# A change to a kernel

A Trainium2 kernel in raw Bass. Each change is traced through the code before it is run; then its result is given, and at the end why.

## The inputs

From the reference program:

~~~python
D_MODEL = 1024
BATCH = 1
SEQ = 256
DEPTH = 2
MOBA_HEADS = 8
HEAD_DIM = D_MODEL // MOBA_HEADS
ROT_DIM = HEAD_DIM // 4
ROPE_THETA = 500000.0
MOBA_BLOCK = 256
MOBA_TOPK = 3
MOBA_Q_CHUNK = 32
DSA_HEADS = 8
DSA_KV_HEADS = 2
DSA_TOPK_MAX = 256
DSA_Q_CHUNK = 128
IDX_HEADS = 8
IDX_DIM = 64
IDX_ROT_DIM = IDX_DIM // 4
D_FF = -(-8 * D_MODEL // (3 * 256)) * 256
MOBA_W = MOBA_HEADS * HEAD_DIM
DSA_QW = DSA_HEADS * HEAD_DIM
DSA_KVW = DSA_KV_HEADS * HEAD_DIM
IDX_QW = IDX_HEADS * IDX_DIM
IN_SIZES = (MOBA_W, MOBA_W, MOBA_W, DSA_QW, DSA_KVW, DSA_KVW, IDX_QW, IDX_DIM, IDX_HEADS, D_MODEL, D_MODEL)
N_IN = 3 * MOBA_W + DSA_QW + 2 * DSA_KVW + IDX_QW + IDX_DIM + IDX_HEADS + 2 * D_MODEL
N_MOD = 6
NORM_EPS = 1e-6
NEG_INF = -1e30
kernel_name = "hybrid_moba_dsa_gated_block"
_drawn_inputs = setup_inputs
def setup_inputs(seed: int = 0) -> dict:
    key = jax.random.key(seed)
    ks = jax.random.split(key, 16)
    f32 = jnp.float32
    x = jax.random.normal(ks[0], (BATCH, SEQ, D_MODEL), f32)
    c = jax.random.normal(ks[1], (BATCH, D_MODEL), f32)
    offset = jax.random.randint(ks[2], (BATCH, 1), 0, 4096, dtype=jnp.int32)
    positions = (offset + jnp.arange(SEQ, dtype=jnp.int32)[None, :]).astype(jnp.int32)
    def nrm(k, shape, fan_in):
        return jax.random.normal(k, shape, f32) * (fan_in ** -0.5)
    def gain(k):
        return 1.0 + 0.05 * jax.random.normal(k, (DEPTH, D_MODEL), f32)
    return {
        "x": x,
        "c": c,
        "positions": positions,
        "w_ada": nrm(ks[3], (DEPTH, D_MODEL, N_MOD * D_MODEL), D_MODEL),
        "b_ada": 0.01 * jax.random.normal(ks[4], (DEPTH, N_MOD * D_MODEL), f32),
        "g_pre_mix": gain(ks[5]),
        "g_post_mix": gain(ks[6]),
        "w_in": nrm(ks[7], (DEPTH, D_MODEL, N_IN), D_MODEL),
        "w_out": nrm(ks[8], (DEPTH, D_MODEL, D_MODEL), D_MODEL),
        "g_pre_ffn": gain(ks[9]),
        "g_post_ffn": gain(ks[10]),
        "w_gate": nrm(ks[11], (DEPTH, D_MODEL, D_FF), D_MODEL),
        "w_up": nrm(ks[12], (DEPTH, D_MODEL, D_FF), D_MODEL),
        "w_down": nrm(ks[13], (DEPTH, D_FF, D_MODEL), D_FF),
    }
def setup_inputs(seed=0):
    import zlib
    import numpy as np
    out = dict(_drawn_inputs(seed))
    spreads = {}
    factors = {}
    for name, (base, spread) in spreads.items():
        noise = np.random.default_rng([zlib.crc32(name.encode()), seed]).standard_normal(out[name].shape)
        drawn = base * np.exp(spread * noise) if base else spread * noise
        out[name] = __import__('jax').numpy.asarray(drawn.astype(out[name].dtype))
    for name, factor in factors.items():
        out[name] = (out[name] * factor).astype(out[name].dtype)
    return out
~~~

## The kernel

This version passes the check below. Parts that the changes do not touch are left out, as marked.

~~~python
from contextlib import ExitStack
import numpy as np
import concourse.bass as bass
from concourse import mybir
P = 128
D = 1024
SEQ = 256
DEPTH = 2
TT = SEQ // P
KT = D // P
DH = 128
HALF = DH // 4 // 2
IH, IDH = 8, 64
IHALF = IDH // 4 // 2
FF = 2816
N_TOP = SEQ // 4
THETA = 500000.0
EPS = 1e-6
# ... lines 19 to 26 left out
N_CHUNK = 15
# ... lines 28 to 30 left out
N_FF = FF // 256
# ... lines 32 to 34 left out
RAW, RING = 3, 5
# ... lines 36 to 50 left out
def down_unit(j):
    return FFN_UNIT + (3 * j + 4 if j < N_FF - 1 else 3 * j + 2)
# ... lines 53 to 78 left out
    return (1, 1, 1, 1, 1, 1, 1, 1, 0, 0, 0), (9,)
def up_splits(j):
# ... lines 81 to 92 stand in the diff
HEADS = len(ATTENDED)
def hybrid_decoder_trunk(nc, x_in, c_in, pos_in, const_in, w_ada, b_ada, gains, w_stream, out):
    with ExitStack() as ctx:
        def sb(name, shape, dt=F32):
            return ctx.enter_context(nc.sbuf_tensor(name, shape, dt))
        def sem(name):
            return ctx.enter_context(nc.semaphore(name))
        ps = ctx.enter_context(nc.psum_tensor("ps", [P, 8, 512], F32))
        QKT, SCO, PTB, OUT = 4, 5, 6, 7
# ... lines 102 to 108 left out
        mixed = sb("mixed", [P, TT, D])
        scale_t = sb("scale_t", [P, D])
        shift_t = sb("shift_t", [P, D])
        gate_t = sb("gate_t", [P, D])
        acc = sb("acc", [P, D])
# ... lines 114 to 120 stand in the diff
        region = sb("region", [P, 4 * SEQ])
        qiT = region[:, :].rearrange("p (b n) -> p b n", b=4)
# ... lines 123 to 130 left out
        ffn_s = relu[:, :, 0:256]
        score = sb("score", [P, 3 * P])
        keep = sb("keep", [P, 3 * P])
        ffn_m = sb("ffn_m", [P, TT, 256])
        m_hi = sb("m_hi", [P, 2, 2, SEQ], F32R)
        m_lo = sb("m_lo", [P, 2, 2, SEQ], F32R)
# ... lines 137 to 149 left out
        icos_t = sb("icos_t", [P, TT, 2 * IHALF])
        isin_t = sb("isin_t", [P, TT, 2 * IHALF])
# ... lines 152 to 158 stand in the diff
        rsum = sb("rsum", [P, 2, TT])
        rinv = sb("rinv", [P, TT])
# ... lines 161 to 163 left out
        s_raw = [sem(f"raw_landed{i}") for i in range(RAW)]
# ... lines 165 to 172 left out
        s_shift = sem("shift_table")
# ... lines 174 to 177 left out
        s_rstd = sem("rstd_ready")
        s_own_rstd = sem("own_rstd_ready")
# ... lines 180 to 182 left out
        s_pj = sem("pj_copied")
# ... lines 184 to 189 left out
        s_sq = sem("squares_summed")
        s_silu = sem("silu_done")
# ... lines 192 to 198 left out
        s_xup = sem("x_updated")
        s_final = sem("half_result_ready")
        s_m = sem("m_ready")
# ... lines 202 to 207 stand in the diff
        s_used = sem("unit_used")
        s_iT = sem("index_turned")
        s_qT = sem("qk_turned")
        s_logit = sem("index_logits")
# ... lines 212 to 214 left out
        s_turn = sem("act_turned")
        s_y = sem("sublayer_out")
        s_up = sem("up_projected")
        s_adasum = sem("modulation_summed")
        s_fed = sem("shift_piece_used")
        N_MM, N_ROPE, N_QT, N_TURN, N_SPLIT = 2 * N_CHUNK, N_CHUNK, N_CHUNK - 2, 12 + 2 * N_FF, 12 + 2 * N_FF
# ... lines 221 to 223 left out
        def piece_at(n):
            if n < ADA_RING:
                return start_at[n], s_ada[n], 16
# ... lines 227 to 233 stand in the diff
        def is_head(c):
            return FIRST_HEAD <= c < N_CHUNK
# ... lines 236 to 241 left out
            return vhead(c, 1 if is_pair(c) else 0)
# ... lines 243 to 255 stand in the diff
        def wait_rstd(eng, n):
            if n in OWN_NORMS:
                eng.wait_ge(s_own_rstd, OWN_NORMS.index(n) + 1)
            else:
                eng.wait_ge(s_rstd, POOL_NORMS.index(n) + 1)
        def wait_multiplied(eng, U):
            l, u = U // UNITS, U % UNITS
# ... lines 263 to 273 stand in the diff
        block = ctx.enter_context(nc.Block())
        @block.sync
        def _(sp):
            pieces = [0]
            def load_unit(l, u):
# ... lines 279 to 281 left out
                if U >= RAW:
                    sp.wait_ge(s_lo, U - RAW + 1)
                n = unit_cols(U % UNITS)
                sp.dma_start(raw[:, U % RAW, 0:n], w_stream[U // UNITS, U % UNITS, :, 0:n]).then_inc(s_raw[U % RAW], 16)
            def load_pieces(count):
                for _ in range(count):
                    n = START_ORDER[pieces[0]] if pieces[0] < START else pieces[0]
                    l, part = MADE[n // KT]
                    dst, landed, _ = piece_at(n)
# ... lines 291 to 336 left out
        def _(pool):
            links = [0]
            def link(ins):
                ins.then_inc(s_pool, 1)
                links[0] += 1
                pool.wait_ge(s_pool, links[0])
# ... lines 343 to 352 left out
            def finish(n, i, l, which):
                reduce(n, i)
                pool.dma_start(tables[i][:, :], gains[which, l:l + 1, :].broadcast_to([P, D])).then_inc(s_gain, 16)
            def finish_shift(n, done):
                reduce(n, 2)
                nc.gpsimd.tensor_copy(shift_t[:, :], acc[:, :]).then_inc(s_shift, 1)
                pool.wait_ge(s_shift, done)
            def wait_norm_used(n):
                l, mid, of, t = NORMS[n]
                if of == "y":
                    pool.wait_ge(s_xup, 4 * l + (0 if mid else 2) + t + 1)
                else:
                    pool.wait_ge(s_h, 8 * l + (4 if mid else 8) + 2 * t + 2)
# ... lines 366 to 376 stand in the diff
            pool.wait_ge(s_const, 32)
            link(nc.gpsimd.tensor_copy(posf[:, :], pos[:, :]))
# ... lines 379 to 407 left out
            for l in range(DEPTH):
# ... lines 409 to 422 left out
                more = l + 1 < DEPTH
                pool.wait_ge(s_xup, 4 * l + 2)
# ... lines 425 to 430 left out
                if more:
                    pool.wait_ge(s_table, 2 + 4 * l + 3)
# ... lines 433 to 440 stand in the diff
                U = l * UNITS + u
                if U >= DEPTH * UNITS:
                    return
                n = unit_cols(U % UNITS)
                act.wait_ge(s_raw[U % RAW], 16 * (U // RAW + 1))
                if U >= RING:
# ... lines 447 to 456 stand in the diff
                    return
                dst = pj[:, c % 3, t, :]
                if c == 1:
                    nc.scalar.activation(dst[:, HALF_QI:2 * HALF_QI], src[:, 0:HALF_QI], ACT.Copy).then_inc(s_pj, 1)
# ... lines 461 to 478 left out
            def softmax_exp(l, v):
# ... lines 480 to 485 left out
                nc.scalar.activation(prob[:, 0:P], sx[:, 0:P], ACT.Exp, bias=nmax[:, v % 2, 0:1], scale=-1.0,
                                     accum_out=rsum[:, v % 2, 0:1])
# ... lines 488 to 520 left out
            def h_hi(l, kind, t):
                for i in range(2):
                    act_hi(l, kind, 2 * t + i, t_hi[:, 4 * i:4 * i + 4, t * P:(t + 1) * P],
                           ps[:, PTB + i, :].rearrange("p (k n) -> p k n", k=4))
            def mix_hi(l, i):
                act_hi(l, "mix", i, m_hi[:, i % 2, :, :], ps[:, QKT, :].rearrange("p (k n) -> p k n", k=2))
            def m_hi_split(l, j, t):
                if j > 1:
                    wait_multiplied(act, l * UNITS + down_unit(j - 2))
                act_hi(l, "m", 2 * j + t, m_hi[:, j % 2, :, t * P:(t + 1) * P],
# ... lines 531 to 575 stand in the diff
                    if s - 1 < N_CHUNK:
                        copy_chunk(l, s - 1, 1)
# ... lines 578 to 597 left out
                    if s >= N_CHUNK:
# ... lines 599 to 608 stand in the diff
                    if j == 1:
                        m_hi_split(l, 0, 1)
                    for t in range(TT):
# ... lines 612 to 628 stand in the diff
            def link(ins):
                ins.then_inc(s_dve, 1)
                links[0] += 1
                dve.wait_ge(s_dve, links[0])
            def split_lo(l, u):
                U = l * UNITS + u
                if U >= DEPTH * UNITS:
                    return
                n = unit_cols(U % UNITS)
                dve.wait_ge(s_hi, U + 1)
                nc.vector.tensor_tensor(w_lo[:, U % RING, 0:n], raw[:, U % RAW, 0:n],
                                        w_hi[:, U % RING, 0:n].bitcast(F32), ALU.subtract).then_inc(s_lo, 1)
            pieces = [0]
            def add_pieces(many):
                for _ in range(many):
# ... lines 644 to 649 left out
                    src, landed, count = piece_at(n)
# ... lines 651 to 656 left out
            def first_scale(half):
                cols = slice(512 * half, 512 * half + 512)
# ... lines 659 to 666 left out
            def rotate(src, dst, heads, width, cos, sin, done):
                half = width // 2
                a = rope_a[:, 0:TT * heads * width].rearrange("p (t h w) -> p t h w", t=TT, h=heads)
                b = rope_b[:, 0:TT * heads * width].rearrange("p (t h w) -> p t h w", t=TT, h=heads)
                for t in range(TT):
# ... lines 672 to 674 left out
                    ins = nc.vector.tensor_tensor(b[:, t], src[:, t], sn, ALU.mult)
                link(ins)
                for t in range(TT):
# ... lines 678 to 682 left out
                    ins = nc.vector.tensor_tensor(x2, a1[:, :, half:], b1[:, :, 0:half], ALU.add)
                ins.then_inc(s_roped, 1)
                dve.wait_ge(s_roped, done)
            def rope(l, c):
# ... lines 687 to 693 stand in the diff
                    link(nc.vector.tensor_copy(kid[:, :, 1, :], kiw[:, :, 0:IDH]))
                    src = kiw[:, :, 0:2 * IHALF].rearrange("p t (h w) -> p t h w", h=1)
                    dst = [(kid[:, t, :, 0:IHALF], kid[:, t, :, IHALF:2 * IHALF]) for t in range(TT)]
# ... lines 697 to 719 left out
            def gate_head(l, c, b):
# ... lines 721 to 729 left out
                for t in range(TT):
                    dst = gtmp[:, t, :] if merge else mixed[:, t, cols]
                    ins = nc.vector.scalar_tensor_tensor(out=dst, in0=ps[:, OUT, t * P:(t + 1) * P],
                                                         scalar=rinv[:, t:t + 1], in1=gates[:, t, :],
                                                         op0=ALU.mult, op1=ALU.mult)
                if merge:
                    link(ins)
                    ins = nc.vector.tensor_tensor(mixed[:, :, cols], mixed[:, :, cols], gtmp, ALU.add)
                ins.then_inc(s_gated, 1)
                dve.wait_ge(s_gated, l * HEADS + v + 1)
            def add_index(l, i):
                dve.wait_ge(s_relu, 4 * l + i + 1)
                for b in range(2):
                    for t, cols in enumerate((slice(0, P), slice(P, 3 * P))):
                        first = i == 0 and b == 0
                        ins = nc.vector.scalar_tensor_tensor(
# ... lines 746 to 761 left out
            def act_lo(l, kind, i, dst, src, hi):
                dve.wait_ge(s_act_hi, l * N_SPLIT + turn_no(kind, i))
                nc.vector.tensor_tensor(dst, src, hi.bitcast(F32), ALU.subtract).then_inc(s_act_lo, 1)
            def h_lo(l, kind, t):
                for i in range(2):
                    at = (slice(None), slice(4 * i, 4 * i + 4), slice(t * P, (t + 1) * P))
                    act_lo(l, kind, 2 * t + i, t_lo[at], ps[:, PTB + i, :].rearrange("p (k n) -> p k n", k=4), t_hi[at])
            def mix_lo(l, i):
                at = (slice(None), i % 2, slice(None), slice(None))
                act_lo(l, "mix", i, m_lo[at], ps[:, QKT, :].rearrange("p (k n) -> p k n", k=2), m_hi[at])
            def m_lo_split(l, j, t):
# ... lines 773 to 799 stand in the diff
                dve.wait_ge(s_dve, made[t])
# ... lines 801 to 831 stand in the diff
            for k in range(KT):
# ... lines 833 to 840 left out
            dve.wait_ge(s_table, 2)
            for t in range(TT):
                scaled(t)
            dve.wait_ge(s_fed, KT)
            normed(-1, False, 0)
            split_lo(0, 0)
            split_lo(0, 1)
            h_lo(0, "h1", 0)
# ... lines 849 to 857 stand in the diff
                        mask_scores(l, vhead(s - 2))
# ... lines 859 to 894 left out
                gate_head(l, c, 0)
# ... lines 896 to 903 stand in the diff
                        split_lo(l, u)
                    add_pieces(max(many - 2, 0))
                    if j == 1:
                        m_lo_split(l, 0, 1)
                    for t in range(TT):
# ... lines 909 to 919 stand in the diff
                    if j:
                        m_lo_split(l, j, 1)
                    split_lo(l, behind[1])
# ... lines 923 to 936 stand in the diff
                if c < 2:
                    if l:
# ... lines 939 to 948 stand in the diff
                        pe.wait_ge(s_act_lo, l * N_SPLIT + turn_no("h1", 2 * t + k // 4))
                    U = l * UNITS + units[k // per]
                    if t == 0 and k % per == 0:
                        pe.wait_ge(s_lo, U + 1)
                    a = (k % per) * cols
                    ins = product(ps[:, bank, 0:cols], t_hi[:, k, t * P:(t + 1) * P], t_lo[:, k, t * P:(t + 1) * P],
# ... lines 955 to 961 stand in the diff
                U = l * UNITS + u
                pe.wait_ge(s_lo, U + 1)
                for n in range(2):
                    for k in range(2):
                        a = k * D + n * 512
# ... lines 967 to 977 stand in the diff
                    ins = nc.tensor.transpose(dst[:, i * P:(i + 1) * P], blk, ident)
                ins.then_inc(signal, 1)
            def turn_h(l, kind, t):
                for i in range(2):
# ... lines 982 to 988 stand in the diff
                for i, bank in enumerate((QKT, PTB)):
                    turn(ps[:, bank, :], [pj[:, 1, t, (2 * i + j) * P:(2 * i + j + 1) * P]
# ... lines 991 to 1000 left out
            def index_logits(l, i):
                pe.wait_ge(s_iqk, 3 * l + 3)
                if i:
                    pe.wait_ge(s_relu, 4 * l + i)
                for b, bank in enumerate((SCO, OUT)):
                    rows = slice(IDH * b, IDH * (b + 1))
                    for t in range(TT):
                        ins = nc.tensor.matmul(ps[:, bank, t * P:(2 * t + 1) * P],
                                               qiT[rows, i, t * P:(t + 1) * P], kiT[rows, 0:(t + 1) * P],
                                               start=True, stop=True)
                ins.then_inc(s_logit, 1)
# ... lines 1012 to 1049 left out
            def first_modulation():
                pe.wait_ge(s_wide, 1)
                for k in range(KT):
                    n = KT + k
                    src, landed, count = piece_at(n)
# ... lines 1055 to 1070 left out
            def turn_mixed(l, i):
                pe.wait_ge(s_gated, l * HEADS + 1 + max(v for v, (_, h) in enumerate(ATTENDED) if h // 2 == i))
                if i < 2:
                    pe.wait_ge(s_qkT, l * N_QT + N_QT - 1 + i)
                if i:
                    pe.wait_ge(s_act_lo, l * N_SPLIT + turn_no("mix", i - 1))
                turn(ps[:, QKT, :],
                     [mixed[:, t, (2 * i + k) * P:(2 * i + k + 1) * P] for k in range(2) for t in range(TT)], s_turn)
# ... lines 1079 to 1085 stand in the diff
                    pe.wait_ge(s_m, 2 * (l * N_FF + j - 1) + t + 1)
                for k in range(KT):
                    if j == 0 and k % 4 == 0:
                        pe.wait_ge(s_act_lo, l * N_SPLIT + turn_no("h2", 2 * t + k // 4))
                    U = l * UNITS + up_unit(j) + k // 4
                    if t == 0 and k % 4 == 0:
                        pe.wait_ge(s_lo, U + 1)
                    a = (k % 4) * 512
                    ins = product(ps[:, QKT + t, :], t_hi[:, k, t * P:(t + 1) * P], t_lo[:, k, t * P:(t + 1) * P],
                                  w_hi[:, U % RING, a:a + 512], w_lo[:, U % RING, a:a + 512], k == 0, k == KT - 1)
                    if t == 1 and k == 3:
                        ins.then_inc(s_used, 1)
                    if between and k == TURN_AT:
                        between()
                ins.then_inc(s_up, 1)
            def turn_m(l, j, t):
# ... lines 1102 to 1112 stand in the diff
                if l:
                    fill(SCO, t_hi[:, 0, 0:P], t_hi[:, 0:2, :], 2 * SEQ, FFN_FILL)
                turn_h(l, "h1", 0)
                if l:
                    fill(SCO, m_hi[:, 0, 0, 0:P], m_hi[:, 0, :, :], 2 * SEQ, TURN_FILL)
# ... lines 1118 to 1133 stand in the diff
                        weigh_values(l, s - 3, 1)
                    if is_head(s - 2):
# ... lines 1136 to 1162 left out
                turn_h(l, "h2", 0)
                fill(SCO, m_hi[:, 0, 0, 0:P], m_hi[:, 0, :, :], 2 * SEQ, TURN_FILL)
# ... lines 1165 to 1171 stand in the diff
                    up(l, j, 1)
# ... lines 1173 to 1183 stand in the diff
    f = lambda a: np.asarray(a)
    w_in, w_out, w_gate, w_up, w_down = map(f, (w_in, w_out, w_gate, w_up, w_down))
# ... lines 1186 to 1236 left out
~~~

## The check

Each version is built for the chip and then run in the instruction-level simulator with its race detector on. The run must end, and the outputs must be finite and agree with the reference within bounds. A version can fail by a data race, a semaphore race, a deadlock, NaN or inf, wrong values, a read of memory that it has not written, or a refusal by the build. The simulator fills memory that was never written with NaN and refuses most reads of bytes that still belong to an earlier tile.

## Change 1, to the kernel above

~~~diff
--- before.py
+++ after.py
@@ -81,12 +81,15 @@
     ahead = [OUT_UNIT + 2 + RING, OUT_UNIT + 3 + RING] if j == 0 else [down_unit(j - 2) + RING] if j > 1 else []
     return ahead, [up_unit(j) + RING, up_unit(j) + 1 + RING]
 START_FILL = (5, 5, 18, 11, 0, 8, 0, 4)
-MIXER_FILL, FFN_FILL, TURN_FILL = 16, 23, 4
+MIXER_FILL, FFN_FILL, TURN_FILL = 16, 4, 4
 TURN_AT = 7
 NORMS = [(-1, False, "x", t) for t in range(TT)] + [n for l in range(DEPTH) for n in (
     (l, mid, of, t) for mid in (True, False) for t in range(TT) for of in ("yx" if mid or l + 1 < DEPTH else "y"))]
-OWN_NORMS = [n for n, (l, _, of, t) in enumerate(NORMS) if l >= 0 and of == "x"]
+OWN_NORMS = [n for n, (l, mid, of, t) in enumerate(NORMS)
+             if l >= 0 and (of == "x" or t == 0 or not mid and l + 1 == DEPTH)]
 POOL_NORMS = [n for n in range(len(NORMS)) if n not in OWN_NORMS]
+def squares(n, half=1):
+    return sum(2 if of == "y" else 1 for _, _, of, _ in NORMS[:n]) + (half + 1 if NORMS[n][2] == "y" else 1)
 def last_norm(n):
     return max((m for m in range(n) if NORMS[m][3] == NORMS[n][3]), default=None)
 ATTENDED = [(dsa, h + b) for dsa, h in HEAD_CHUNKS for b in range(1 + dsa)]
@@ -114,7 +117,7 @@
         tables = (gate_t, scale_t, shift_t)
         pj = sb("pj", [P, 3, TT, 512])
         hbuf = pj[:, :, :, :].rearrange("p b t n -> p b (t n)")
-        junk = hbuf[:, 2, :]
+        junk = mixed[:, 0, :]
         kiw = sb("kiw", [P, TT, SMALL])
         kid = sb("kid", [P, TT, 2, IDH])
         kiT = sb("kiT", [P, SEQ])
@@ -152,7 +155,7 @@
         wis = sb("wis", [P, TT, IH])
         gtmp = kiT[:, :].rearrange("p (t n) -> p t n", t=TT)
         max8 = sb("max8", [P, 2, 8])
-        ssq = sb("ssq", [P, TT])
+        ssq = sb("ssq", [P, TT, 2])
         rstd = sb("rstd", [P, TT])
         rms = sb("rms", [P, TT, 2])
         nmax = sb("nmax", [P, 2, TT])
@@ -202,6 +205,7 @@
         s_adause = sem("ada_used")
         s_table = sem("table_made")
         s_dve = sem("dve_chain")
+        s_scaled = sem("x_scaled_on_pool")
         s_ones = sem("ones_set")
         s_wide = sem("wide_c_made")
         s_mm = sem("projected")
@@ -227,7 +231,9 @@
             if n < START - ADA_RING:
                 return start_at[n], s_pro[n - ADA_RING], 16
             return ada[:, n % ADA_RING, :], s_ada[n % ADA_RING], 16 * (2 + (n - START + ADA_RING) // ADA_RING)
-        def mm_no(c, t):
+        def mm_no(l, c, t):
+            if l and c < 3:
+                return 3 * t + c + 1
             return 2 * t + c + 1 if c < 2 else 2 * c + t + 1
         def turn_no(kind, i):
             return {"h1": 0, "mix": 4, "h2": 8, "m": 12}[kind] + i + 1
@@ -243,13 +249,23 @@
         used_units = ([chunk_units(c)[0] for c in range(N_CHUNK) if c != 1] + [OUT_UNIT + i for i in range(KT // 2 - 1)]
                       + sorted([up_unit(j) for j in range(N_FF)] + [down_unit(j) for j in range(N_FF - 1)]))
         N_USED = len(used_units)
-        def inverse_rms(engine, link, t, done):
+        def y_no(l, mid, t, half=1):
+            return 2 * (4 * l + (0 if mid else 2) + t) + half + 1
+        def inverse_rms(engine, link, n, done):
+            _, _, of, t = NORMS[n]
             u, y, e = rms[:, t, 0:1], rstd[:, t:t + 1], rms[:, t, 1:2]
-            link(engine.tensor_scalar(u, ssq[:, t:t + 1], EPS, 0.5, ALU.add, ALU.mult))
+            if of == "y":
+                link(engine.tensor_scalar(u, ssq[:, t, 0:1], ssq[:, t, 1:2], EPS / 2, ALU.add, ALU.add))
+            else:
+                link(engine.tensor_scalar(u, ssq[:, t, 0:1], EPS / 2, None, ALU.add))
             link(engine.tensor_scalar(y.bitcast(I32), u.bitcast(I32), -0.5, RSQRT_BITS, ALU.mult, ALU.add))
             for step in range(NEWTON):
-                link(engine.tensor_scalar(e, y, u, y, ALU.mult, ALU.mult))
-                ins = engine.tensor_scalar(y, e, 1.5, y, ALU.subtract, ALU.mult)
+                if engine is nc.vector:
+                    link(engine.scalar_tensor_tensor(out=e, in0=y, scalar=u, in1=y, op0=ALU.mult, op1=ALU.mult))
+                    ins = engine.scalar_tensor_tensor(out=y, in0=e, scalar=1.5, in1=y, op0=ALU.subtract, op1=ALU.mult)
+                else:
+                    link(engine.tensor_scalar(e, y, u, y, ALU.mult, ALU.mult))
+                    ins = engine.tensor_scalar(y, e, 1.5, y, ALU.subtract, ALU.mult)
                 if step < NEWTON - 1:
                     link(ins)
             ins.then_inc(done, 1)
@@ -263,11 +279,11 @@
             if u in used_units:
                 eng.wait_ge(s_used, l * N_USED + used_units.index(u) + 1)
             elif u < OUT_UNIT:
-                eng.wait_ge(s_mm, l * N_MM + mm_no(u // 2, 1))
+                eng.wait_ge(s_mm, l * N_MM + mm_no(l, u // 2, 1))
             elif u == FFN_UNIT - 1:
-                eng.wait_ge(s_y, 4 * l + 2)
+                eng.wait_ge(s_y, y_no(l, True, 1))
             elif u == UNITS - 1:
-                eng.wait_ge(s_y, 4 * l + 4)
+                eng.wait_ge(s_y, y_no(l, False, 1))
             else:
                 j = [up_unit(j) + 1 for j in range(N_FF)].index(u)
                 eng.wait_ge(s_up, 2 * (l * N_FF + j) + 2)
@@ -366,11 +382,10 @@
             def norm(n):
                 if n in OWN_NORMS:
                     return
-                t = NORMS[n][3]
-                pool.wait_ge(s_sq, n + 1)
+                pool.wait_ge(s_sq, squares(n))
                 if n > 1:
                     wait_norm_used(last_norm(n))
-                inverse_rms(nc.gpsimd, link, t, s_rstd)
+                inverse_rms(nc.gpsimd, link, n, s_rstd)
             seed(acc, 0, SC1, s_bias0[0])
             seed(gate_t, 0, SH1, s_bias0[1])
             pool.dma_start(scale_t[:, :], gains[0, 0:1, :].broadcast_to([P, D])).then_inc(s_gain0, 16)
@@ -433,8 +448,13 @@
                     finish(n + 4, 1, l + 1, 0)
                     pool.wait_ge(s_table, 2 + 4 * l + 4)
                     finish_shift(n + 5, 2 * l + 2)
-                for i in range(6 + 8 * l, min(10 + 8 * l, len(NORMS))):
-                    norm(i)
+                if more:
+                    pool.wait_ge(s_table, 2 + 4 * l + 4)
+                    for t in range(TT):
+                        norm(NORMS.index((l, False, "y", t)))
+                        pool.wait_ge(s_xup, 4 * l + 2 + t + 1)
+                        nc.gpsimd.tensor_tensor(hbuf[:, 2 * t, :], x[:, t, :], scale_t[:, :],
+                                                ALU.mult).then_inc(s_scaled, 1)
         @block.scalar
         def _(act):
             def split_hi(l, u):
@@ -447,10 +467,8 @@
                     wait_multiplied(act, U - RING)
                 nc.scalar.activation(w_hi[:, U % RING, 0:n], raw[:, U % RAW, 0:n], ACT.Copy).then_inc(s_hi, 1)
             def copy_chunk(l, c, t):
-                act.wait_ge(s_mm, l * N_MM + mm_no(c, t))
+                act.wait_ge(s_mm, l * N_MM + mm_no(l, c, t))
                 src = ps[:, (c % 2) + 2 * t, :]
-                if c < 2:
-                    act.wait_ge(s_turn, l * N_TURN + turn_no("h1", 3))
                 if c == 0:
                     nc.scalar.activation(kiw[:, t, :], src[:, 0:SMALL], ACT.Copy)
                     nc.scalar.activation(pj[:, 1, t, 0:HALF_QI], src[:, SMALL:FIRST_COLS[0]], ACT.Copy).then_inc(s_pj, 1)
@@ -531,45 +549,76 @@
                        ps[:, PTB + t, 0:256].rearrange("p (k n) -> p k n", k=2))
             def sum_squares(n):
                 l, mid, of, t = NORMS[n]
-                count = 4 * l + (0 if mid else 2) + t + 1
-                if of == "y":
-                    act.wait_ge(s_y, count)
-                elif l < 0:
+                if l < 0:
                     act.wait_ge(s_x, 16)
-                else:
-                    act.wait_ge(s_xup, count)
+                elif of == "x":
+                    act.wait_ge(s_xup, 4 * l + (0 if mid else 2) + t + 1)
                 if n > 1:
                     wait_rstd(act, last_norm(n))
                 if n:
-                    act.wait_ge(s_sq, n)
-                src = x[:, t, :] if of == "x" else ps[:, 2 * t:2 * t + 2, :].rearrange("p b n -> p (b n)")
+                    act.wait_ge(s_sq, squares(n - 1))
                 dst = junk if l >= 0 else ps[:, 0:2, :].rearrange("p b n -> p (b n)")
-                nc.scalar.activation(dst, src, ACT.Square, scale=float(D) ** -0.5,
-                                     accum_out=ssq[:, t:t + 1]).then_inc(s_sq, 1)
-            def border(l, mid):
-                to, kind = (l, "h2") if mid else (l + 1, "h1")
-                own = [n for n, norm in enumerate(NORMS) if norm[:2] == (l, mid)]
-                for n in own:
-                    if l >= 0 and NORMS[n][2:] == ("x", 1):
-                        h_hi(to, kind, 0)
-                    sum_squares(n)
-                if l >= 0 and to < DEPTH:
-                    h_hi(to, kind, 1)
+                if of == "x":
+                    nc.scalar.activation(dst, x[:, t, :], ACT.Square, scale=(2.0 * D) ** -0.5,
+                                         accum_out=ssq[:, t, 0:1]).then_inc(s_sq, 1)
+                    return
+                for half in range(2):
+                    act.wait_ge(s_y, y_no(l, mid, t, half))
+                    nc.scalar.activation(dst[:, 512 * half:512 * half + 512], ps[:, 2 * t + half, :], ACT.Square,
+                                         scale=(2.0 * D) ** -0.5, accum_out=ssq[:, t, half:half + 1]).then_inc(s_sq, 1)
+            def middle(l):
+                sum_squares(NORMS.index((l, True, "y", 0)))
+                sum_squares(NORMS.index((l, True, "x", 0)))
+                sum_squares(NORMS.index((l, True, "y", 1)))
+                h_hi(l, "h2", 0)
+                sum_squares(NORMS.index((l, True, "x", 1)))
+                h_hi(l, "h2", 1)
             act.wait_ge(s_c, 16)
             nc.scalar.activation(cs[:, :], cT[:, :], ACT.Silu).then_inc(s_cs, 1)
             act.wait_ge(s_ang, 1)
             nc.scalar.activation(ang[:, 4:6], ang[:, 2:4], ACT.Sin).then_inc(s_sin, 1)
-            border(-1, False)
+            for t in range(TT):
+                sum_squares(t)
             for u in range(RAW - 1):
                 split_hi(0, u)
             h_hi(0, "h1", 0)
             split_hi(0, RAW - 1)
             h_hi(0, "h1", 1)
+            def silu(l, j, t):
+                n = l * N_FF + j
+                act.wait_ge(s_up, 2 * n + t + 1)
+                if n:
+                    act.wait_ge(s_m, 2 * n + t - 1)
+                nc.scalar.activation(ffn_s[:, t, :], ps[:, QKT + t, 0:256], ACT.Silu).then_inc(s_silu, 1)
+            def last_block(l):
+                j, more = N_FF - 1, l + 1 < DEPTH
+                ahead, behind = up_splits(j)
+                split_hi(l, ahead[0])
+                silu(l, j, 0)
+                m_hi_split(l, j, 0)
+                sum_squares(NORMS.index((l, False, "y", 0)))
+                split_hi(l, behind[0])
+                if more:
+                    sum_squares(NORMS.index((l, False, "x", 0)))
+                silu(l, j, 1)
+                m_hi_split(l, j, 1)
+                split_hi(l, behind[1])
+                if more:
+                    h_hi(l + 1, "h1", 0)
+                sum_squares(NORMS.index((l, False, "y", 1)))
+                if more:
+                    split_hi(l + 1, RAW)
+                    split_hi(l + 1, RAW + 1)
+                    copy_chunk(l + 1, 0, 0)
+                    sum_squares(NORMS.index((l, False, "x", 1)))
+                    copy_chunk(l + 1, 1, 0)
+                    h_hi(l + 1, "h1", 1)
+                    copy_chunk(l + 1, 2, 0)
+            copy_chunk(0, 0, 0)
+            for u in range(RAW, RING):
+                split_hi(0, u)
+            copy_chunk(0, 1, 0)
             for l in range(DEPTH):
-                copy_chunk(l, 0, 0)
-                for u in range(RAW, RING):
-                    split_hi(l, u)
-                copy_chunk(l, 1, 0)
                 for s in range(2, N_CHUNK + 3):
                     if s == 2:
                         copy_chunk(l, 0, 1)
@@ -599,10 +648,10 @@
                         split_hi(l, SPLITS[s][-1])
                     if s in (3, 4):
                         rectify(l, 2 * (s - 3) + 1)
-                    if s < N_CHUNK:
+                    if s < N_CHUNK and (s > 2 or l == 0):
                         copy_chunk(l, s, 0)
-                border(l, True)
-                for j in range(N_FF):
+                middle(l)
+                for j in range(N_FF - 1):
                     ahead, behind = up_splits(j)
                     for u in ahead[:1]:
                         split_hi(l, u)
@@ -612,17 +661,13 @@
                         if t:
                             for u in ahead[1:]:
                                 split_hi(l, u)
-                        act.wait_ge(s_up, 2 * (l * N_FF + j) + t + 1)
-                        n = l * N_FF + j
-                        if n:
-                            act.wait_ge(s_m, 2 * n + t - 1)
-                        nc.scalar.activation(ffn_s[:, t, :], ps[:, QKT + t, 0:256], ACT.Silu).then_inc(s_silu, 1)
+                        silu(l, j, t)
                     m_hi_split(l, j, 0)
                     split_hi(l, behind[0])
                     if j:
                         m_hi_split(l, j, 1)
                     split_hi(l, behind[1])
-                border(l, False)
+                last_block(l)
         @block.vector
         def _(dve):
             links = [0]
@@ -687,7 +732,7 @@
                 done = l * N_ROPE + c + 1
                 if c == 0 and l == 0:
                     dve.wait_ge(s_rope_t, 1)
-                dve.wait_ge(s_pj, l * N_MM + (3 if c == 0 else 2 * c + 2))
+                dve.wait_ge(s_pj, l * N_MM + mm_no(l, c, 1))
                 if c == 0:
                     nc.vector.tensor_scalar(wis[:, :, :], kiw[:, :, IDH:], float(IH) ** -0.5, None, ALU.mult)
                     nc.vector.tensor_copy(kid[:, :, 0, :], kiw[:, :, 0:IDH])
@@ -773,27 +818,32 @@
                 at = (slice(None), j % 2, slice(None), slice(t * P, (t + 1) * P))
                 act_lo(l, "m", 2 * j + t, m_lo[at], ps[:, PTB + t, 0:256].rearrange("p (k n) -> p k n", k=2), m_hi[at])
             def scaled(t):
-                nc.vector.tensor_tensor(hbuf[:, t, :], x[:, t, :], scale_t[:, :], ALU.mult).then_inc(s_dve, 1)
+                nc.vector.tensor_tensor(hbuf[:, 2 * t, :], x[:, t, :], scale_t[:, :], ALU.mult).then_inc(s_dve, 1)
                 links[0] += 1
                 made[t] = links[0]
             def normed(l, mid, t):
-                n = NORMS.index((l, mid, "x", t))
-                if n in OWN_NORMS:
-                    dve.wait_ge(s_sq, n + 1)
-                    inverse_rms(nc.vector, link, t, s_own_rstd)
-                wait_rstd(dve, n)
-                dve.wait_ge(s_dve, made[t])
+                wait_rstd(dve, NORMS.index((l, mid, "x", t)))
+                if mid or l < 0:
+                    dve.wait_ge(s_dve, made[t])
+                else:
+                    dve.wait_ge(s_scaled, TT * l + t + 1)
                 for i in range(2):
                     cols = slice(512 * i, 512 * i + 512)
                     shift = shift_t[:, cols] if l >= 0 else ps[:, QKT + i, :]
-                    nc.vector.scalar_tensor_tensor(out=hbuf[:, t, cols], in0=hbuf[:, t, cols],
+                    nc.vector.scalar_tensor_tensor(out=hbuf[:, 2 * t, cols], in0=hbuf[:, 2 * t, cols],
                                                    scalar=rstd[:, t:t + 1], in1=shift,
                                                    op0=ALU.mult, op1=ALU.add).then_inc(s_h, 1)
+            def own_rstd(l, mid, of, t):
+                n = NORMS.index((l, mid, of, t))
+                dve.wait_ge(s_sq, squares(n))
+                inverse_rms(nc.vector, link, n, s_own_rstd)
             def gated(l, mid, t):
-                dve.wait_ge(s_sq, NORMS.index((l, mid, "y", t)) + 1)
-                nc.vector.tensor_tensor(hbuf[:, t, :], ps[:, 2 * t:2 * t + 2, :].rearrange("p b n -> p (b n)"),
-                                        gate_t[:, :], ALU.mult).then_inc(s_dve, 1)
-                links[0] += 1
+                for half in range(2):
+                    cols = slice(512 * half, 512 * half + 512)
+                    dve.wait_ge(s_sq, squares(NORMS.index((l, mid, "y", t)), half))
+                    nc.vector.tensor_tensor(hbuf[:, 2 * t, cols], ps[:, 2 * t + half, :], gate_t[:, cols],
+                                            ALU.mult).then_inc(s_dve, 1)
+                    links[0] += 1
                 made[t] = links[0]
             def added(l, mid, t):
                 wait_rstd(dve, NORMS.index((l, mid, "y", t)))
@@ -801,31 +851,65 @@
                 if not mid and l + 1 == DEPTH:
                     for i in range(2):
                         cols = slice(512 * i, 512 * i + 512)
-                        nc.vector.scalar_tensor_tensor(out=x[:, t, cols], in0=hbuf[:, t, cols], scalar=rstd[:, t:t + 1],
+                        nc.vector.scalar_tensor_tensor(out=x[:, t, cols], in0=hbuf[:, 2 * t, cols], scalar=rstd[:, t:t + 1],
                                                        in1=x[:, t, cols], op0=ALU.mult, op1=ALU.add).then_inc(s_final, 1)
                     return
-                nc.vector.scalar_tensor_tensor(out=x[:, t, :], in0=hbuf[:, t, :], scalar=rstd[:, t:t + 1],
+                nc.vector.scalar_tensor_tensor(out=x[:, t, :], in0=hbuf[:, 2 * t, :], scalar=rstd[:, t:t + 1],
                                                in1=x[:, t, :], op0=ALU.mult, op1=ALU.add).then_inc(s_xup, 1)
                 dve.wait_ge(s_xup, 4 * l + (0 if mid else 2) + t + 1)
             made = [0, 0]
-            def border(l, mid):
-                to, kind = (l, "h2") if mid else (l + 1, "h1")
-                more = to < DEPTH
-                gated(l, mid, 0)
-                added(l, mid, 0)
+            def middle(l):
+                gated(l, True, 0)
+                own_rstd(l, True, "y", 0)
+                added(l, True, 0)
+                dve.wait_ge(s_table, 2 + 4 * l + 2)
+                scaled(0)
+                dve.wait_ge(s_shift, 2 * l + 1)
+                own_rstd(l, True, "x", 0)
+                normed(l, True, 0)
+                gated(l, True, 1)
+                h_lo(l, "h2", 0)
+                added(l, True, 1)
+                scaled(1)
+                own_rstd(l, True, "x", 1)
+                normed(l, True, 1)
+                h_lo(l, "h2", 1)
+            def gate_up(l, j, t):
+                dve.wait_ge(s_silu, 2 * (l * N_FF + j) + t + 1)
+                if j:
+                    dve.wait_ge(s_turn, l * N_TURN + turn_no("m", 2 * (j - 1) + t))
+                nc.vector.tensor_tensor(ffn_m[:, t, :], ffn_s[:, t, :], ps[:, QKT + t, 256:512],
+                                        ALU.mult).then_inc(s_m, 1)
+            def last_block(l):
+                j, more = N_FF - 1, l + 1 < DEPTH
+                ahead, behind = up_splits(j)
+                split_lo(l, ahead[0])
+                gate_up(l, j, 0)
+                m_lo_split(l, j, 0)
+                gated(l, False, 0)
+                own_rstd(l, False, "y", 0)
+                added(l, False, 0)
+                split_lo(l, behind[0])
+                gate_up(l, j, 1)
                 if more:
-                    dve.wait_ge(s_table, 2 + 4 * l + (2 if mid else 4))
-                    scaled(0)
-                    dve.wait_ge(s_shift, 2 * l + (1 if mid else 2))
-                    normed(l, mid, 0)
-                gated(l, mid, 1)
+                    own_rstd(l, False, "x", 0)
+                m_lo_split(l, j, 1)
                 if more:
-                    h_lo(to, kind, 0)
-                added(l, mid, 1)
+                    dve.wait_ge(s_shift, 2 * l + 2)
+                    normed(l, False, 0)
+                    h_lo(l + 1, "h1", 0)
+                    split_lo(l, behind[1])
+                gated(l, False, 1)
                 if more:
-                    scaled(1)
-                    normed(l, mid, 1)
-                    h_lo(to, kind, 1)
+                    split_lo(l + 1, RAW)
+                else:
+                    own_rstd(l, False, "y", 1)
+                added(l, False, 1)
+                if more:
+                    split_lo(l + 1, RAW + 1)
+                    own_rstd(l, False, "x", 1)
+                    normed(l, False, 1)
+                    h_lo(l + 1, "h1", 1)
             nc.vector.memset(ones[:, :], 1.0).then_inc(s_ones, 1)
             dve.wait_ge(s_ones, 1)
             dve.wait_ge(s_cs, 1)
@@ -849,9 +933,9 @@
             normed(-1, False, 1)
             split_lo(0, 2)
             h_lo(0, "h1", 1)
+            for u in range(RAW, RING):
+                split_lo(0, u)
             for l in range(DEPTH):
-                for u in range(RAW, RING):
-                    split_lo(l, u)
                 add_pieces(sum(MIX_PIECES[1]))
                 for s in range(2, N_CHUNK + 1):
                     if is_head(s - 2):
@@ -896,8 +980,8 @@
                 mix_lo(l, 3)
                 split_lo(l, SPLITS[N_CHUNK + 1][0])
                 split_lo(l, SPLITS[N_CHUNK + 2][0])
-                border(l, True)
-                for j in range(N_FF):
+                middle(l)
+                for j in range(N_FF - 1):
                     ahead, behind = up_splits(j)
                     many = ffn_pieces(l)[0][j]
                     for u in ahead[:1]:
@@ -909,11 +993,7 @@
                         if t:
                             for u in ahead[1:]:
                                 split_lo(l, u)
-                        dve.wait_ge(s_silu, 2 * (l * N_FF + j) + t + 1)
-                        if j:
-                            dve.wait_ge(s_turn, l * N_TURN + turn_no("m", 2 * (j - 1) + t))
-                        nc.vector.tensor_tensor(ffn_m[:, t, :], ffn_s[:, t, :], ps[:, QKT + t, 256:512],
-                                                ALU.mult).then_inc(s_m, 1)
+                        gate_up(l, j, t)
                     m_lo_split(l, j, 0)
                     split_lo(l, behind[0])
                     add_pieces(min(many, 1))
@@ -923,14 +1003,14 @@
                     add_pieces(many > 1)
                     if j in ffn_pieces(l)[1]:
                         make_table(4 * l + 3 + ffn_pieces(l)[1].index(j))
-                border(l, False)
+                last_block(l)
         @block.tensor
         def _(pe):
             def product(dst, hi, lo, w_h, w_l, first, last):
                 nc.tensor.matmul(dst, hi, w_h, start=first, stop=False)
                 nc.tensor.matmul(dst, hi, w_l, start=False, stop=False)
                 return nc.tensor.matmul(dst, lo, w_h, start=False, stop=last)
-            def project(l, c, t, between=None):
+            def project(l, c, t, between=None, at=KT // 2 - 1):
                 units = chunk_units(c)
                 cols = FIRST_COLS[c] if c < 2 else 512
                 bank = (c % 2) + 2 * t
@@ -939,10 +1019,8 @@
                         pe.wait_ge(s_xup, 4 * l - 1 + t)
                     else:
                         pe.wait_ge(s_table, 2)
-                elif c == 2:
-                    pe.wait_ge(s_pj, l * N_MM + 1 + 2 * t)
                 else:
-                    pe.wait_ge(s_pj, l * N_MM + mm_no(c - 2, t))
+                    pe.wait_ge(s_pj, l * N_MM + mm_no(l, c - 2, t))
                 per = KT // len(units)
                 for k in range(KT):
                     if c == 0 and k % 4 == 0:
@@ -955,7 +1033,7 @@
                                   w_hi[:, U % RING, a:a + cols], w_lo[:, U % RING, a:a + cols], k == 0, k == KT - 1)
                     if t == 1 and k == per - 1 < KT - 1:
                         ins.then_inc(s_used, 1)
-                    if between and k == KT // 2 - 1:
+                    if between and k == at:
                         between()
                 ins.then_inc(s_mm, 1)
             def down(l, u, t, hi, lo, first, last, between=None):
@@ -967,11 +1045,11 @@
                         ins = product(ps[:, 2 * t + n, :], hi[:, k, t * P:(t + 1) * P], lo[:, k, t * P:(t + 1) * P],
                                       w_hi[:, U % RING, a:a + 512], w_lo[:, U % RING, a:a + 512],
                                       first and k == 0, last and k == 1)
+                    if last:
+                        ins.then_inc(s_y, 1)
                     if between and n == 0:
                         between()
-                if last:
-                    ins.then_inc(s_y, 1)
-                elif t == 1:
+                if not last and t == 1:
                     ins.then_inc(s_used, 1)
             def turn(dst, blocks, signal):
                 for i, blk in enumerate(blocks):
@@ -982,7 +1060,7 @@
                     pe.wait_ge(s_h, 8 * l + (0 if kind == "h1" else 4) + 2 * t + i + 1)
                     if t:
                         pe.wait_ge(s_act_lo, l * N_SPLIT + turn_no(kind, i))
-                    turn(ps[:, PTB + i, :], [hbuf[:, t, (4 * i + k) * P:(4 * i + k + 1) * P] for k in range(4)], s_turn)
+                    turn(ps[:, PTB + i, :], [hbuf[:, 2 * t, (4 * i + k) * P:(4 * i + k + 1) * P] for k in range(4)], s_turn)
             def turn_index(l):
                 pe.wait_ge(s_roped, l * N_ROPE + 2)
                 turn(ps[:, OUT, :], [kid[:, t, :, :].rearrange("p a n -> p (a n)") for t in range(TT)], s_iT)
@@ -1079,7 +1157,7 @@
             def out_unit(l, i, t, between=None):
                 pe.wait_ge(s_act_lo, l * N_SPLIT + turn_no("mix", i))
                 if i == 0:
-                    pe.wait_ge(s_pj, l * N_MM + mm_no(N_CHUNK - 1, t))
+                    pe.wait_ge(s_pj, l * N_MM + mm_no(l, N_CHUNK - 1, t))
                 down(l, OUT_UNIT + i, t, m_hi[:, i % 2], m_lo[:, i % 2], i == 0, i == KT // 2 - 1, between)
             def up(l, j, t, between=None):
                 if j:
@@ -1102,11 +1180,11 @@
                 pe.wait_ge(s_m, 2 * (l * N_FF + j) + t + 1)
                 pe.wait_ge(s_act_lo, l * N_SPLIT + (turn_no("m", 2 * (j - 1) + t) if j else turn_no("h2", 2 + t)))
                 turn(ps[:, PTB + t, :], [ffn_m[:, t, k * P:(k + 1) * P] for k in range(2)], s_turn)
-            def down_chunk(l, j, t):
+            def down_chunk(l, j, t, between=None):
                 pe.wait_ge(s_act_lo, l * N_SPLIT + turn_no("m", 2 * j + t))
                 if j == 0:
                     pe.wait_ge(s_xup, 4 * l + 1 + t)
-                down(l, down_unit(j), t, m_hi[:, j % 2], m_lo[:, j % 2], j == 0, j == N_FF - 1)
+                down(l, down_unit(j), t, m_hi[:, j % 2], m_lo[:, j % 2], j == 0, j == N_FF - 1, between)
             first_modulation()
             pe.wait_ge(s_const, 32)
             for l in range(DEPTH):
@@ -1118,16 +1196,26 @@
                 else:
                     fill(2, ones[:, :], ones[:, :], P, 14)
                 project(l, 0, 0)
-                project(l, 1, 0, lambda: turn_h(l, "h1", 1))
+                if l:
+                    project(l, 1, 0)
+                    project(l, 2, 0, lambda: turn_h(l, "h1", 1), KT - 2)
+                else:
+                    project(l, 1, 0, lambda: turn_h(l, "h1", 1))
                 project(l, 0, 1)
                 project(l, 1, 1)
                 for s in range(2, N_CHUNK + 2):
-                    if s < N_CHUNK:
+                    if s == 2:
+                        project(l, 2, 1 if l else 0)
+                    elif s == 3 and l:
+                        project(l, s, 0, lambda: index_logits(l, 0))
+                    elif s < N_CHUNK:
                         project(l, s, 0)
                     else:
                         out_unit(l, s - N_CHUNK, 0)
                     if s == 2:
                         turn_index(l)
+                        if l:
+                            continue
                     elif s - 1 < N_CHUNK:
                         turn_qk(l, s - 1)
                     if is_pair(s - 3):
@@ -1165,7 +1253,7 @@
                 up(l, 0, 0, lambda: turn_h(l, "h2", 1))
                 up(l, 0, 1)
                 turn_m(l, 0, 0)
-                for j in range(1, N_FF):
+                for j in range(1, N_FF - 1):
                     up(l, j, 0)
                     if j == 1:
                         turn_m(l, 0, 1)
@@ -1173,11 +1261,11 @@
                     turn_m(l, j, 0)
                     down_chunk(l, j - 1, 0)
                     turn_m(l, j, 1)
-                    if j < N_FF - 1:
-                        down_chunk(l, j - 1, 1)
-                down_chunk(l, N_FF - 1, 0)
-                for j in (N_FF - 2, N_FF - 1):
-                    down_chunk(l, j, 1)
+                    down_chunk(l, j - 1, 1)
+                for t in range(TT):
+                    up(l, N_FF - 1, t)
+                    down_chunk(l, N_FF - 2, t, lambda: turn_m(l, N_FF - 1, t))
+                    down_chunk(l, N_FF - 1, t)
 _INS = ("x_in", "c_in", "pos_in", "const_in", "w_ada", "b_ada", "gains", "w_stream")
 def laid_out(x, c, positions, w_ada, b_ada, g_pre_mix, g_post_mix, w_in, w_out, g_pre_ffn, g_post_ffn,
              w_gate, w_up, w_down):
~~~

### Trace

1. Diff in order.
- FFN_FILL 23→4. OWN_NORMS grows; `squares` added.
- `junk` moves from `hbuf[:, 2, :]` to `mixed[:, 0, :]`; `ssq` becomes [P,TT,2]; `s_scaled` is new.
- `mm_no` takes l; `y_no` added; `inverse_rms` takes n and uses `scalar_tensor_tensor` on Vector.
- Pool: layer-end norms replaced, plus a `tensor_tensor` into `hbuf[:, 2 * t, :]`.
- Scalar: the s_turn wait leaves `copy_chunk`; squares by halves; `middle`, `silu`, `last_block`; copies and splits hoisted.
- Vector: `hbuf` index t→2t, `own_rstd`, halved `gated`, `middle`, `gate_up`, `last_block`.
- Tensor: s_y per half, project(2,0) early when l=1, `continue` at s=2, new FFN tail.

2. s_mm/s_pj numbering. For l=1 PE projects (0,0),(1,0),(2,0),(0,1),(1,1),(2,1). `3 * t + c + 1` gives 1..6, and c=3 gives 7. For l=0 the order (0,0),(1,0),(0,1),(1,1),(2,0),(2,1) gives 1..6. Scalar copies follow both orders: `last_block(0)` does three copies, s=2 does (0,1),(1,1), `(s > 2 or l == 0)` drops the repeated (2,0), and s=3 does (2,1). Rope waits 4, 5, 6 in layer 1 and 3, 4, 6 in layer 0. Consistent.

3. Banks in the projections. project(2,0) writes bank 0 after s_pj 31, copy (0,0). project(2,1) writes bank 2 after 34, copy (0,1). project(3,0) takes bank 1 after 32 and project(3,1) bank 3 after 35. c<2 waits s_xup 3+t, which follows the reads of y. No overlap.

4. Does removing the s_turn wait in `copy_chunk` let it overwrite untransposed h? Chunks 0 and 1 write `pj[:, 1]`; h now lives in slots 0 and 2. Chunk 2 writes slot 2, but its s_mm follows `turn_h(l, "h1", 1)` on PE: inside project(2,0) at k=6 for l=1, and inside project(1,0) for l=0. The Trainium skill's TensorE page has matmuls start and complete in program order, and a transpose is a matmul, so s_mm 33 covers the turn.

5. s_y and s_sq. `down` now increments once per n when last: 8 per layer. `y_no(0, False, 0, 0)` = 5, the first FFN half; `y_no(0, True, 1)` = 4; `y_no(0, False, 1)` = 8. Squares run y0,x0,y1,x1 in both `middle` and `last_block`, matching NORMS; y counts 2 and x counts 1. squares(0)=1, squares(1)=2, squares(2,0)=3, squares(2)=4, squares(3)=5.

6. PSUM collisions on the halves. The PSUM page makes two engines on one bank and quadrant an error. Scalar reads bank 2t after half 0 while PE writes bank 2t+1. Vector reads bank 2t only after that half's s_sq, while Scalar is on 2t+1; its half 1 waits the second increment. Separated.

7. Norm arithmetic. Scale (2D)^-0.5 makes each sum half the mean square share; `ssq0 + ssq1 + EPS/2` equals the old (ms+EPS)*0.5. (y*u)*y and (e-1.5)*y match the old steps. Operands are SBUF and start at partition 0, so they share a quadrant.

8. rstd counts. NORMS indices are 2..9 for layer 0 and 10..15 for layer 1. OWN: 2,3,5,6,7,9,10,11,13,14,15. Vector runs y0,x0,x1,y0,x0,x1, then y0,x0,x1,y0,y1: the same order. POOL: 0,1,4,8,12. Pool's n=8 waits s_h 8, the end of `normed(0, True, 1)`. Pool's mid-norm call is left out; it skips OWN entries.

9. Pool's scaled write. It waits s_table 6, then s_xup 3+t for layer 0, so `added` has read `hbuf[:, 2 * t]`. `normed` waits `s_scaled` 1+t. t=0 does not depend on norm 8; t=1 comes after norm 8, which needs only s_sq and s_h. No loop of waits.

10. `junk` in `mixed`. The mid squares wait on s_y from PE, issued after `turn_mixed` has read all of `mixed`. The last square into it before layer 1's `gate_head` is x1 of layer 0; Vector takes its s_sq in `own_rstd` before that `gate_head`. Ordered both ways.

11. Ring at j=10. With FFN offsets down_8=28, up_10=29,30, down_9=31 and down_10=32 (the up offsets inferred from `down_unit`), ahead is 33 (next layer's unit 0) and behind 34, 35; then RAW and RAW+1 are 36, 37. Slots wait on units 28, 29, 30, 31, 32: s_used, s_used, s_up, s_used, s_y 8. All are raised by PE without those new units. s_hi and s_lo stay ascending. In layer 1 U reaches DEPTH*UNITS and the splits return.

12. Deadlock run of `last_block(0)`. Scalar: silu(10,0), m_hi(10,0) after the turn inside down(9,0), y0 squares; Vector then does gated 0, own y0, added 0 → s_xup 3; Scalar's x0 proceeds. up(10,1) is already issuable; silu(10,1), gate_up, `turn_m` inside down(9,1), m_hi/m_lo, down(10,1). Vector's normed 0 needs Pool's scaled 0 and s_shift 2. PE turns h1 0; Scalar's h_hi, y1, splits 36, 37; Vector's gated 1, split_lo 36, added 1 via Pool, split_lo 37. project(0,0) needs units 33, 34 and h_lo 0, both earlier on Vector; copy (0,0) then frees x1, normed 1, and the turn in project(2,0). The chain drains.

13. Turn banks. `turn_h(1, "h1", 0)` writes PTB and OUT, last read by m(10,0) and m(10,1). PE's own down(10,1) waited act_lo for the latter. The SCO fill follows `turn_m(10,1)`, which waited s_m after both reads of bank 5. Covered.

14. Do pieces go missing at j=10? `last_block` has no `add_pieces` or `make_table`. The visible return ends `0, 0, 0), (9,)`, so nothing is due at j=10 there. The other layer's return is left out.

15. `continue` at s=2 for l=1 skips left-out lines; project(2,1) and `index_logits(l, 0)` reappear in printed lines. `index_logits` waits s_iqk, so banks 5 and 7 are free. The skipped body cannot be checked.

16. Start of kernel: `scaled(1)` now writes slot 2 before `dve.wait_ge(s_fed, KT)`. Whether `start_at` places a shift piece there is in left-out lines. No printed line shows a clash; this remains the main uncertainty.

17. Weighing: every printed wait closes. The riskiest new access is Pool's write into `hbuf`, closed by `pool.wait_ge(s_xup, 4 * l + 2 + t + 1)` and `dve.wait_ge(s_scaled, TT * l + t + 1)`. The forecast is a pass, with doubt left for the start buffers and the skipped s=2 body.

Verdict before the run: it passes the check (chance of passing: 75 in 100).

### Result

The version passed the check. It also gave the right result on a Trainium2 chip.

## Why change 1 passed

A near version failed with a data race:

~~~text
PsumBankConflict: PSUM bank conflict (core 0): Activation READ(ps) and the earlier DVE READ(ps) both use PSUM bank 0, partitions 0-31, and nothing orders them: the earlier instruction is DVE instruction #405 and engine Activation is only synchronized with DVE instructions through #402.
Prior Instruction I-2815 : DVE TensorTensor wait:S[sublayer_out]>=1 out=[dt.float32@pj_set:[[3072, 128], [1, 1024]]] in=[dt.float32@ps_set:[[4096, 128], [1, 1024]], dt.float32@gate_t_set:[[1024, 128], [1, 1024]]] op=AluOpType.mult  update:S[dve_chain]++1
[cut]
~~~

From that version to this one (the hunks that bear on the fault; 6 others are left out):

~~~diff
--- before.py
+++ after.py
@@ -87,6 +87,8 @@
     (l, mid, of, t) for mid in (True, False) for t in range(TT) for of in ("yx" if mid or l + 1 < DEPTH else "y"))]
 OWN_NORMS = [n for n, (l, mid, of, t) in enumerate(NORMS)
-             if l >= 0 and (of == "x" or not mid and (t == 0 or l + 1 == DEPTH))]
+             if l >= 0 and (of == "x" or t == 0 or not mid and l + 1 == DEPTH)]
 POOL_NORMS = [n for n in range(len(NORMS)) if n not in OWN_NORMS]
+def squares(n, half=1):
+    return sum(2 if of == "y" else 1 for _, _, of, _ in NORMS[:n]) + (half + 1 if NORMS[n][2] == "y" else 1)
 def last_norm(n):
     return max((m for m in range(n) if NORMS[m][3] == NORMS[n][3]), default=None)
@@ -543,19 +550,21 @@
             def sum_squares(n):
                 l, mid, of, t = NORMS[n]
-                count = 4 * l + (0 if mid else 2) + t + 1
-                if of == "y":
-                    act.wait_ge(s_y, count)
-                elif l < 0:
+                if l < 0:
                     act.wait_ge(s_x, 16)
-                else:
-                    act.wait_ge(s_xup, count)
+                elif of == "x":
+                    act.wait_ge(s_xup, 4 * l + (0 if mid else 2) + t + 1)
                 if n > 1:
                     wait_rstd(act, last_norm(n))
                 if n:
-                    act.wait_ge(s_sq, n)
-                src = x[:, t, :] if of == "x" else ps[:, 2 * t:2 * t + 2, :].rearrange("p b n -> p (b n)")
+                    act.wait_ge(s_sq, squares(n - 1))
                 dst = junk if l >= 0 else ps[:, 0:2, :].rearrange("p b n -> p (b n)")
-                nc.scalar.activation(dst, src, ACT.Square, scale=float(D) ** -0.5,
-                                     accum_out=ssq[:, t:t + 1]).then_inc(s_sq, 1)
+                if of == "x":
+                    nc.scalar.activation(dst, x[:, t, :], ACT.Square, scale=(2.0 * D) ** -0.5,
+                                         accum_out=ssq[:, t, 0:1]).then_inc(s_sq, 1)
+                    return
+                for half in range(2):
+                    act.wait_ge(s_y, y_no(l, mid, t, half))
+                    nc.scalar.activation(dst[:, 512 * half:512 * half + 512], ps[:, 2 * t + half, :], ACT.Square,
+                                         scale=(2.0 * D) ** -0.5, accum_out=ssq[:, t, half:half + 1]).then_inc(s_sq, 1)
             def middle(l):
                 sum_squares(NORMS.index((l, True, "y", 0)))
@@ -827,11 +836,13 @@
             def own_rstd(l, mid, of, t):
                 n = NORMS.index((l, mid, of, t))
-                dve.wait_ge(s_sq, n + 1)
-                inverse_rms(nc.vector, link, t, s_own_rstd)
+                dve.wait_ge(s_sq, squares(n))
+                inverse_rms(nc.vector, link, n, s_own_rstd)
             def gated(l, mid, t):
-                dve.wait_ge(s_y, 4 * l + (0 if mid else 2) + t + 1)
-                nc.vector.tensor_tensor(hbuf[:, 2 * t, :], ps[:, 2 * t:2 * t + 2, :].rearrange("p b n -> p (b n)"),
-                                        gate_t[:, :], ALU.mult).then_inc(s_dve, 1)
-                links[0] += 1
+                for half in range(2):
+                    cols = slice(512 * half, 512 * half + 512)
+                    dve.wait_ge(s_sq, squares(NORMS.index((l, mid, "y", t)), half))
+                    nc.vector.tensor_tensor(hbuf[:, 2 * t, cols], ps[:, 2 * t + half, :], gate_t[:, cols],
+                                            ALU.mult).then_inc(s_dve, 1)
+                    links[0] += 1
                 made[t] = links[0]
             def added(l, mid, t):
~~~

The easiest place to break is a sublayer output `ps[:, 2 * t + half, :]`, which Scalar squares and Vector multiplies by `gate_t`. Both engines only read it, yet the Trainium skill's PSUM page makes two engines on one bank and quadrant a collision, reads against reads included. The message applies the same rule.

The line that holds is, in `gated`, `dve.wait_ge(s_sq, squares(NORMS.index((l, mid, "y", t)), half))`. Scalar raises `s_sq` on completing its square of that half. For layer 0, middle, t=0 the waits are 3 and 4, so Vector takes bank 0 while Scalar may be on bank 1.

The near version's `gated` waited on `s_y` alone. Its `sum_squares` waited on the same `s_y` count, and its other waits, on an earlier norm's rstd and on its own earlier squares, do not follow this read by `gated`. Once PE signalled, both could read the bank. The message shows this: DVE #405 waits only `S[sublayer_out]>=1`, reads 1024 columns of `ps` and writes `pj`; Activation is synchronized with DVE only through #402. The Activation instruction is unnamed; likely it is the Square of `sum_squares` for the same y.

The kernel before change 1 was protected by `dve.wait_ge(s_sq, NORMS.index((l, mid, "y", t)) + 1)`.

The trace in hindsight. The forecast was right. Step 6 decided it: "Vector reads bank 2t only after that half's s_sq" is the exact order that the near version lacked, and step 5's counts recompute (`squares(2, 0)` is 3, `squares(2)` is 4; `y_no(0, False, 0, 0)` is 5). Steps 14, 15 and 16 rested partly on left-out lines, and step 11 inferred the up offsets. Step 15's "so banks 5 and 7 are free" depends on which unseen instruction raises `s_iqk`. The pass settles these doubts, the start buffers and the skipped s=2 body, for the simulator; the chip run gave the right result as well.

To carry over. When a change moves or splits a PSUM read that two engines share, check that one engine waits on the other's completion for that bank; both waiting on the matmul's semaphore leaves the two reads unordered.
